# A change to a kernel

A Trainium2 kernel in raw Bass. Each change is traced through the code before it is run; then its result is given, and at the end why.

## The inputs

From the reference program:

~~~python
D_MODEL = 1024
BATCH = 1
SEQ = 128
DEPTH = 1
DEC_BATCH = 1
DEC_SEQ = 256
PAST_LEN = 128
GRID_W = 64
D_CONV = 512
CONV_W = 3
N_GLA_HEADS = 4
HEAD_DK = 128
HEAD_DV = 128
D_GLA_K = N_GLA_HEADS * HEAD_DK
D_GLA_V = N_GLA_HEADS * HEAD_DV
GLA_RANK = 16
GLA_GATE_NORM = 16.0
GLA_CHUNK = 64
N_EXPERTS = 64
TOP_K = 8
D_EXPERT = 256
D_SHARED = 256
ROUTED_SCALE = 2.5
EPS = 1e-6
SPLIT_SIZES = (D_CONV, D_CONV, D_CONV, D_GLA_K, D_GLA_K, D_GLA_V, D_GLA_V, GLA_RANK, GLA_RANK, D_MODEL, D_MODEL)
D_IN_PROJ = sum(SPLIT_SIZES)
kernel_name = "hybrid_diffusion_conv_gla_moe_step"
_drawn_inputs = setup_inputs
def setup_inputs(seed: int = 0) -> dict:
    key = jax.random.key(seed)
    ks = jax.random.split(key, 32)
    nrm = lambda i, shape, s: jax.random.normal(ks[i], shape, jnp.float32) * s
    L = DEPTH
    return {
        "x_prompt": nrm(0, (BATCH, SEQ, D_MODEL), 1.0),
        "x_sample": nrm(1, (DEC_BATCH, DEC_SEQ, D_MODEL), 1.0),
        "state_gla": nrm(2, (DEC_BATCH, DEPTH, 2, N_GLA_HEADS, HEAD_DK, HEAD_DV), 0.5),
        "c": nrm(3, (DEC_BATCH, D_MODEL), 1.0),
        "c_ctx": nrm(4, (D_MODEL,), 1.0),
        "w_mod": nrm(5, (L, D_MODEL, 6 * D_MODEL), 0.5 * D_MODEL ** -0.5),
        "b_mod": nrm(6, (L, 6 * D_MODEL), 0.02),
        "norm1_w": 1.0 + nrm(7, (L, D_MODEL), 0.02),
        "w_in": nrm(8, (L, D_MODEL, D_IN_PROJ), D_MODEL ** -0.5),
        "conv_w": nrm(9, (L, CONV_W, D_CONV), CONV_W ** -0.5),
        "conv_b": nrm(10, (L, D_CONV), 0.02),
        "w_decay": nrm(11, (L, 2, GLA_RANK, D_GLA_K), GLA_RANK ** -0.5),
        "b_decay": nrm(12, (L, 2, D_GLA_K), 0.1),
        "gla_norm_w": 1.0 + nrm(13, (L, N_GLA_HEADS, HEAD_DV), 0.02),
        "w_br_conv": nrm(14, (L, D_CONV, D_MODEL), D_CONV ** -0.5),
        "w_br_gla": nrm(15, (L, D_GLA_V, D_MODEL), D_GLA_V ** -0.5),
        "w_out": nrm(16, (L, D_MODEL, D_MODEL), D_MODEL ** -0.5),
        "norm2_w": 1.0 + nrm(17, (L, D_MODEL), 0.02),
        "w_router": nrm(18, (L, D_MODEL, N_EXPERTS), D_MODEL ** -0.5),
        "b_router": nrm(19, (L, N_EXPERTS), 0.01),
        "w_gate_e": nrm(20, (L, N_EXPERTS, D_MODEL, D_EXPERT), D_MODEL ** -0.5),
        "w_up_e": nrm(21, (L, N_EXPERTS, D_MODEL, D_EXPERT), D_MODEL ** -0.5),
        "w_down_e": nrm(22, (L, N_EXPERTS, D_EXPERT, D_MODEL), D_EXPERT ** -0.5),
        "w_gate_s": nrm(23, (L, D_MODEL, D_SHARED), D_MODEL ** -0.5),
        "w_up_s": nrm(24, (L, D_MODEL, D_SHARED), D_MODEL ** -0.5),
        "w_down_s": nrm(25, (L, D_SHARED, D_MODEL), D_SHARED ** -0.5),
        "final_norm_w": 1.0 + nrm(26, (D_MODEL,), 0.02),
    }
def setup_inputs(seed=0):
    import zlib
    import numpy as np
    out = dict(_drawn_inputs(seed))
    spreads = {}
    factors = {'state_gla': 7.984,
     'conv_b': 21.588,
     'gla_norm_w': 17.115,
     'final_norm_w': 21.423,
     'norm2_w': 4.194}
    for name, (base, spread) in spreads.items():
        noise = np.random.default_rng([zlib.crc32(name.encode()), seed]).standard_normal(out[name].shape)
        drawn = base * np.exp(spread * noise) if base else spread * noise
        out[name] = __import__('jax').numpy.asarray(drawn.astype(out[name].dtype))
    for name, factor in factors.items():
        out[name] = (out[name] * factor).astype(out[name].dtype)
    return out
~~~

## The kernel

This version passes the check below. Parts that the changes do not touch are left out, as marked.

~~~python
from contextlib import ExitStack
import concourse.bass as bass
from concourse import mybir
F32 = mybir.dt.float32
BF16 = mybir.dt.bfloat16
I32 = mybir.dt.int32
U8 = mybir.dt.uint8
ALU = mybir.AluOpType
ACT = mybir.ActivationFunctionType
AX = mybir.AxisListType
P = 128
D = 1024
KT = D // P
CTX = 128
LAT = 256
TOK = CTX + LAT
NT = TOK // P
SEQ_OF = [0, 1, 1]
SLOTS = 96
GRID = 64
DC = 512
CT = DC // P
NH = 4
CHUNK = 64
NCH = TOK // CHUNK
RANK = 16
GATE_NORM = 16.0
NE = 64
TOPK = 8
DE = 256
ROUTED_SCALE = 2.5
EPS = 1e-6
CLAMP = 80.0 * GATE_NORM
C_U, C_GB, C_GC, C_Q, C_K, C_V, C_GO, C_LR = (512 * i for i in range(8))
C_GBC = C_LR + 2 * RANK
C_GBG = C_GBC + D
UNITS = 5
UNIT = 2048
NXS = 4
FAR = 8192.0
SCAN = {0: [0, 1, 2, 3, 4, 5], 1: [1, 0, 5, 4, 3, 2]}
LAST = {0: CHUNK - 1, 1: 0}
MID = {0: CHUNK // 2 - 1, 1: CHUNK // 2}
def plan_units():
    units = [("mod", 0, k) for k in range(KT)]
    for name in ("u", "gc", "gb", "k", "q", "v", "go"):
        units += [(name, i) for i in range(2)]
    for name in ("gbc", "gbg"):
        units += [(name, i) for i in range(4)]
    for g in (1, 2):
        units += [("mod", g, k) for k in range(KT)]
    units += [("wbc", 0), ("wbg", 0), ("wbc", 1), ("wbg", 1)]
    units += [("wo", i) for i in range(4)]
    return units
def plan_jobs():
    jobs = [("mod", 0), ("modT",), ("cols",)]
    jobs += [("xT", k) for k in range(KT)]
    jobs += [("lr",)] + [("z", d, h) for d in range(2) for h in range(NH)]
    for name in ("u", "gc", "gb", "k", "q"):
        jobs += [(name, c) for c in range(CT)]
    jobs += [("v", t) for t in range(NT)]
    jobs += [("go", c) for c in range(CT)]
    jobs += [("kt", d, h) for d in range(2) for h in range(NH)]
    for h in range(NH):
        jobs += [("sc", d, h) for d in range(2)]
        jobs += [("up", d, h, i) for d in range(2) for i in range(2)]
        jobs += [("o", h)]
        if h:
            jobs += [("ss", h - 1)]
    jobs += [("ss", NH - 1)]
    jobs += [("gbc", n) for n in range(KT)] + [("gbg", n) for n in range(KT)]
    for g in (1, 2):
        jobs += [("mod", g)]
    jobs += [("bg1", s, i) for s in range(2) for i in range(2)]
    for n in range(KT):
        jobs += [("mc", n), ("mg", n)]
    jobs += [("out", i, t) for i in range(2) for t in range(NT)]
    jobs += [("bg2", s, i) for s in range(2) for i in range(2)]
    for s in range(2):
        for i in range(2):
            jobs += [("ba", s, i), ("bb", s, i)]
    jobs += [("h2T", k) for k in range(KT)]
    jobs += [("r", t) for t in range(NT)]
    jobs += [("sgu", t) for t in range(NT)]
    jobs += [("pos", t) for t in range(NT)] + [("cnt",)]
    jobs += [("shT", t) for t in range(NT)]
    jobs += [("sy", t, i) for t in range(NT) for i in range(2)]
    return jobs
def program(nc, x_prompt, x_sample, state_gla, c, c_ctx, w_mod, b_mod, norm1_w, w_in, conv_w, conv_b,
            w_decay, b_decay, gla_norm_w, w_br_conv, w_br_gla, w_out, norm2_w, w_router, b_router,
            w_gate_e, w_up_e, w_down_e, w_gate_s, w_up_s, w_down_s, final_norm_w,
            y_prompt, y_sample, new_state):
    units = plan_units()
    unit_at = {u: n for n, u in enumerate(units)}
    jobs = plan_jobs()
    bank_of = {j: n % 8 for n, j in enumerate(jobs)}
    turn_of = {j: n // 8 for n, j in enumerate(jobs)}
    h2_dram = nc.dram_tensor("h2_rows", [TOK, D], F32).ap()
    rows_dram = nc.dram_tensor("expert_rows", [TOK * TOPK, D], F32).ap()
    with ExitStack() as ctx:
        def sem(name):
            return ctx.enter_context(nc.semaphore(name))
        SIZE = 53200
        arena = ctx.enter_context(nc.sbuf_tensor("arena", [P, SIZE], F32))
        banks = [ctx.enter_context(nc.psum_tensor(f"bank{i}", [P, 512], F32)) for i in range(8)]
        top = [0]
        def take(n):
            a = top[0]
            top[0] += n
            assert top[0] <= SIZE, (top[0], SIZE)
            return a
        def at(a, *shape):
            n = 1
            for s in shape:
                n *= s
            v = arena[:, a:a + n]
            if len(shape) == 2:
                return v.rearrange("p (a b) -> p a b", b=shape[1])
            if len(shape) == 3:
                return v.rearrange("p (a b c) -> p a b c", b=shape[1], c=shape[2])
            if len(shape) == 4:
                return v.rearrange("p (a b c d) -> p a b c d", b=shape[1], c=shape[2], d=shape[3])
            return v
# ... lines 124 to 126 left out
        conv_rows = CTX + 2 + (LAT // GRID) * (GRID + 2)
        u_sb = at(a_mix, CT, TOK)
        gated_u = at(a_mix + 1536, CT, conv_rows)
        gb_sb = at(a_mix + 1536 + CT * conv_rows, CT, TOK)
        kT = at(a_mix, NH, TOK)
        qT = at(a_mix + 1536, NH, TOK)
        v_sb = at(a_mix + 3072, NT, DC)
        merged = at(a_mix, KT, TOK)
        y_conv = at(take(1536), CT, TOK)
        y_gla = at(take(1536), NH, TOK)
        rms_o = at(take(1536), NH, TOK)
# ... lines 138 to 176 left out
        def score_tile(n):
            return at(a_x + 3 * NE * n, NT, NE)
# ... lines 179 to 197 left out
        place = at(a_rows + 960, NT, NE)
# ... lines 199 to 207 left out
        before = arena[:, take(64):top[0]].bitcast(BF16)
# ... lines 209 to 221 left out
        scond = at(take(16), 2, KT)
# ... lines 223 to 232 left out
        S = {n: sem(n) for n in sem_names}
# ... lines 234 to 236 left out
        def bank(job):
            return banks[bank_of[job]]
        def full(eng, job):
            eng.wait_ge(bank_full[bank_of[job]], turn_of[job] + 1)
        def drained(eng, job):
            eng.wait_ge(bank_free[bank_of[job]], turn_of[job] + 1)
        def free(ins, job):
            ins.then_inc(bank_free[bank_of[job]], 1)
        w_in0, w_mod0 = w_in[0], w_mod[0]
        w_in_col = {"u": C_U, "gb": C_GB, "gc": C_GC, "q": C_Q, "k": C_K, "v": C_V, "go": C_GO,
                    "gbc": C_GBC, "gbg": C_GBG}
        def last_job(u):
            if u[0] == "mod":
                return ("mod", u[1])
            if u[0] in ("wbc", "wbg"):
                return ("m" + u[0][2], 4 * u[1] + 3)
            if u[0] == "wo":
                return ("out", u[1] // 2, NT - 1)
            if u[0] == "v":
                return ("v", NT - 1)
            return (u[0], 2 * u[1] + 1)
        def unit_source(u):
            if u[0] == "mod":
                return w_mod0[:, u[1] * 2048:(u[1] + 1) * 2048].rearrange("(p k) n -> k p n", k=KT)[u[2]]
            if u[0] in ("wbc", "wbg"):
                w = (w_br_conv if u[0] == "wbc" else w_br_gla)[0]
                return w[:, u[1] * 512:(u[1] + 1) * 512].rearrange("(k p) n -> p k n", p=P)
            if u[0] == "wo":
                return w_out[0][:, u[1] * 256:(u[1] + 1) * 256].rearrange("(k p) n -> p k n", p=P)
            c0 = w_in_col[u[0]] + 256 * u[1]
            return w_in0[:, c0:c0 + 256].rearrange("(k p) n -> p k n", p=P)
        def unit_view(u):
            n = unit_at[u]
            v = ring[:, n % UNITS, :]
            if u[0] == "mod":
                return v
            if u[0] in ("wbc", "wbg"):
                return v.rearrange("p (k n) -> p k n", k=4)
            return v.rearrange("p (k n) -> p k n", k=KT)
# ... lines 276 to 279 left out
        X = []
# ... lines 281 to 285 left out
        def load_expert(eng, x, e, u):
            for n, w in enumerate((w_gate_e, w_up_e)):
                eng.dma_start(expert_w[:, u, UNIT * n:UNIT * n + UNIT].rearrange("p (k f) -> p k f", k=KT),
                              w[0, bass.ds(e, 1)].rearrange("a (k p) f -> p (a k) f", p=P)).then_inc(x["w_in"][u], 16)
            eng.dma_start(expert_w[:, u, 2 * UNIT:3 * UNIT].rearrange("p (k n) -> p k n", k=2),
                          w_down_e[0, bass.ds(e, 1)].rearrange("a (k p) n -> p (a k) n", p=P)).then_inc(x["w_in"][u], 16)
        def is_first(e):
            return isinstance(e, int) and e == 0
        def is_second(e):
            return isinstance(e, int) and e == 1
        def earlier_in(n, e, u, each):
            return (e - u % n) * (each // n)
        def spill(eng, body):
            eng.wait_ge(S["tokens_ready"], 1)
            most = eng.value_load(most_i[0:1, 0:1], min_val=0, max_val=TOK)
            for c in range(1, TOK // SLOTS):
                with eng.If(most > SLOTS * c):
                    body(eng, X[1], c)
        def sp_spill(sp, x, c):
            sp.wait_ge(X[0]["y_done"], NE)
            with sp.Fori(0, NE) as e:
                sp.wait_ge(x["y_done"], e + (1 + NE * (c - 1)))
                load_expert(sp, x, e, 0)
# ... lines 309 to 366 left out
            def link(ins):
                chain["count"] += 1
                ins.then_inc(x["dve_chain"], 1)
                dve.wait_ge(x["dve_chain"], chain["count"])
# ... lines 371 to 381 left out
        def gather_rows(pool, x, b, copied):
            pool.wait_ge(x["index_copied"], copied)
            pool.sem_inc(x["index_seen"], 1)
            pool.indirect_dma_start(out=x_g[b][0:SLOTS, :], out_offset=None, in_=h2_dram,
                                    in_offset=bass.IndirectOffsetOnAxis(ap=current[0:SLOTS, b:b + 1], axis=0),
                                    bounds_check=bound["gather"], oob_is_err=False).then_inc(x["gathered"][b], 16)
        def scatter_rows(pool, x, b, copied):
            pool.wait_ge(x["index_copied"], copied)
            pool.sem_inc(x["index_seen"], 1)
            pool.indirect_dma_start(out=rows_dram,
                                    out_offset=bass.IndirectOffsetOnAxis(ap=current[0:SLOTS, 4 + b:5 + b], axis=0),
                                    in_=y_e[b][0:SLOTS, :], in_offset=None,
                                    bounds_check=bound["scatter"], oob_is_err=False).then_inc(x["scattered"][b], 16)
        bound, chain = {}, {"count": 0}
        def rows_to_features(pe, b):
            for k in range(KT):
                ins = pe.transpose(banks[k // 4][:, P * (k % 4):P * (k % 4) + SLOTS],
                                   x_g[b][0:SLOTS, P * k:P * k + P], ident[0:SLOTS, 0:SLOTS])
            return ins
        def gate_up_products(pe, b, u):
            w = expert_w[:, u, 0:2 * UNIT].rearrange("p (m k f) -> p m k f", m=2, f=DE)
            for m in range(2):
                for f in range(2):
                    c = P * (2 * m + f)
                    for k in range(KT):
                        ins = pe.matmul(banks[2 + b][:, c:c + SLOTS], w[:, m, k, P * f:P * f + P],
                                        x_T[:, b, k, 0:SLOTS], start=(k == 0), stop=(k == KT - 1))
            return ins
        def down_products(pe, b, u):
            w = expert_w[:, u, 2 * UNIT:3 * UNIT].rearrange("p (k n) -> p k n", k=2)
            for k in range(2):
                for i in range(2):
                    ins = pe.matmul(banks[5 + i][0:SLOTS, :], actT_e[:, b, P * k:P * k + SLOTS],
                                    w[:, k, 512 * i:512 * i + 512], start=(k == 0), stop=(k == 1))
            return ins
        def blocks(a):
            return a.rearrange("p (k s) -> p k s", s=P)[:, :, 0:SLOTS]
        def x_copy_source(i):
            return blocks(banks[i][:, :])
        def silu_product(dve, b):
            return dve.tensor_tensor(blocks(actT_e[:, b, :]), blocks(sil_e[:, b, :]),
                                     blocks(banks[2 + b][:, DE:2 * DE]), ALU.mult)
        def silu_of(act, b):
            return act.activation(blocks(sil_e[:, b, :]), blocks(banks[2 + b][:, 0:DE]), ACT.Silu)
        def weighted_a(dve, b, e):
            return dve.tensor_scalar(y_e[b][0:SLOTS, 0:512], banks[5][0:SLOTS, :], wt[0:SLOTS, bass.ds(e, 1)], None,
                                     ALU.mult)
        def weighted_b(act, b, e):
            return act.activation(y_e[b][0:SLOTS, 512:1024], banks[6][0:SLOTS, :], ACT.Copy,
                                  scale=wt[0:SLOTS, bass.ds(e, 1)])
# ... lines 432 to 468 left out
        def pe_experts(pe, x):
            def transpose_x(e, u):
                pe.wait_ge(x["gathered"][u], earlier_in(4, e, u, 16) + 16)
                if not is_first(e):
                    pe.wait_ge(x["xT_a"], e)
                    pe.wait_ge(x["xT_b"], e)
                rows_to_features(pe, u).then_inc(x["xtr_done"], 1)
            def gate_up(e, u):
                pe.wait_ge(x["w_in"][u], earlier_in(4, e, u, 48) + 48)
                pe.wait_ge(x["xT_a"], e + 1)
                pe.wait_ge(x["xT_b"], e + 1)
                if not is_first(e) and not is_second(e):
                    pe.wait_ge(x["act_done"], e - 1)
                gate_up_products(pe, u % 2, u).then_inc(x["gu_done"], 1)
            def down(e, u):
                pe.wait_ge(x["act_done"], e + 1)
                if not is_first(e):
                    pe.wait_ge(x["y_a"], e)
                    pe.wait_ge(x["y_b"], e)
                down_products(pe, u % 2, u).then_inc(x["y_done"], 1)
            transpose_x(0, 0)
            transpose_x(1, 1)
            gate_up(0, 0)
            def step(e, u, gate=True, rows=True):
                if gate:
                    gate_up(e + 1, (u + 1) % 4)
                if rows:
                    transpose_x(e + 2, (u + 2) % 4)
                down(e, u)
# ... lines 498 to 504 left out
        def act_experts(act, x):
            def silu(e, u):
                act.wait_ge(x["gu_done"], e + 1)
                if not is_first(e) and not is_second(e):
                    act.wait_ge(x["act_done"], e - 1)
                silu_of(act, u % 2).then_inc(x["sil_done"], 1)
            def x_half(e, u):
                act.wait_ge(x["xtr_done"], e + 1)
                if not is_first(e) and not is_second(e):
                    act.wait_ge(x["gu_done"], e - 1)
                act.activation(x_T[:, u % 2, 4:8, 0:SLOTS], x_copy_source(1), ACT.Copy)\
                    .then_inc(x["xT_b"], 1)
            def y_half(e, u):
                act.wait_ge(x["y_done"], e + 1)
                if not isinstance(e, int) or e >= 4:
                    act.wait_ge(x["scattered"][u], earlier_in(4, e, u, 16))
                weighted_b(act, u, e).then_inc(x["y_b"], 1)
            x_half(0, 0)
            x_half(1, 1)
            silu(0, 0)
            def step(e, u, gate=True, rows=True):
                if gate:
                    silu(e + 1, (u + 1) % 4)
                if rows:
                    x_half(e + 2, (u + 2) % 4)
                y_half(e, u)
# ... lines 531 to 537 left out
        def dve_experts(dve, x):
            def gated(e, u):
                dve.wait_ge(x["sil_done"], e + 1)
                if not is_first(e) and not is_second(e):
                    dve.wait_ge(x["y_done"], e - 1)
                silu_product(dve, u % 2).then_inc(x["act_done"], 1)
            def x_half(e, u):
                dve.wait_ge(x["xtr_done"], e + 1)
                if not is_first(e) and not is_second(e):
                    dve.wait_ge(x["gu_done"], e - 1)
                dve.tensor_copy(x_T[:, u % 2, 0:4, 0:SLOTS], x_copy_source(0)).then_inc(x["xT_a"], 1)
            def y_half(e, u):
                dve.wait_ge(x["y_done"], e + 1)
                if not isinstance(e, int) or e >= 4:
                    dve.wait_ge(x["scattered"][u], earlier_in(4, e, u, 16))
                weighted_a(dve, u, e).then_inc(x["y_a"], 1)
            x_half(0, 0)
            x_half(1, 1)
            gated(0, 0)
            def step(e, u, gate=True, rows=True):
                if gate:
                    gated(e + 1, (u + 1) % 4)
                if rows:
                    x_half(e + 2, (u + 2) % 4)
                y_half(e, u)
# ... lines 563 to 569 left out
        def pool_experts(pool, link):
# ... lines 571 to 575 left out
            def gather(e, u):
                if not isinstance(e, int) or e >= 4:
                    pool.wait_ge(x["xtr_done"], e - 3)
                pool.tensor_copy(current[:, u:u + 1], gather_i[:, bass.ds(e, 1)]).then_inc(x["index_copied"], 1)
                gather_rows(pool, x, u, copies(e, 0))
            def scatter(e, u):
                pool.wait_ge(x["y_a"], e + 1)
                pool.wait_ge(x["y_b"], e + 1)
                pool.tensor_copy(current[:, 4 + u:5 + u], scatter_i[:, bass.ds(e, 1)]).then_inc(x["index_copied"], 1)
                scatter_rows(pool, x, u, copies(e, 1))
            def copies(e, which):
                if which == 1:
                    if isinstance(e, int):
                        return min(e + 4, NE) + e + 1
                    return 2 * e + 5
                if isinstance(e, int):
                    return e + 1 + max(e - 3, 0)
                return 2 * e - 2
            for u in range(3):
                gather(u, u)
            def step(e, u, rows=True):
                if rows:
                    gather(e + 3, (u + 3) % 4)
                scatter(e, u)
# ... lines 600 to 610 left out
        def vector_part_a(dve, link):
# ... lines 612 to 628 left out
            dve.wait_ge(S["mod_b_in"], 16 * 8)
            def mod_bias(g):
                job = ("mod", g)
                full(dve, job)
                for q in range(4):
                    r = slice(32 * q, 32 * q + 2)
                    ins = dve.tensor_tensor(mod_rows[r, g, :], bank(job)[r, :], mod_rows[r, g, :], ALU.add)
                free(ins, job)
                drained(dve, job)
# ... lines 638 to 655 left out
            for k in range(0, KT, 2):
                job = ("xT", k)
                full(dve, job)
                for s, (a, b) in enumerate(((0, CTX), (CTX, TOK))):
                    ins = dve.tensor_scalar(hT[:, k, a:b], bank(job)[:, a:b], scale1[:, k, s:s + 1],
                                            modT[:, k // 4, k % 4, s:s + 1], ALU.mult, ALU.add)
# ... lines 662 to 680 left out
            def chunks(f, d):
                return f[:, d].rearrange("p h (c t) -> p (h c) t", t=CHUNK)
# ... lines 683 to 697 left out
            def rows_of(a):
                return (a[:, 0:CTX], a[:, CTX + 2:].rearrange("p (r t) -> p r t", t=GRID + 2)[:, :, 0:GRID])
            for n in range(CT):
                job = ("gc", n)
                full(dve, job)
                drained(dve, ("u", n))
# ... lines 704 to 709 left out
                drained(dve, job)
            for n in range(CT):
                line = gated_u[:, n, :]
                w = conv_rows - 2
                link(dve.tensor_scalar(conv_acc[:, 0:w], line[:, 1:w + 1], cols[:, 20 + n:21 + n], cols[:, 28 + n:29 + n],
                                       ALU.mult, ALU.add))
                for tap, off in ((0, 0), (2, 2)):
                    link(dve.scalar_tensor_tensor(out=conv_acc[:, 0:w], in0=line[:, off:off + w],
                                                  scalar=cols[:, 16 + 4 * tap + n:17 + 4 * tap + n],
                                                  in1=conv_acc[:, 0:w], op0=ALU.mult, op1=ALU.add))
                drained(dve, ("gb", n))
                ctx_row, lat_rows = rows_of(conv_acc)
                dve.tensor_tensor(y_conv[:, n, 0:CTX], ctx_row, gb_sb[:, n, 0:CTX], ALU.mult)
                link(dve.tensor_tensor(y_conv[:, n, CTX:TOK].rearrange("p (r t) -> p r t", t=GRID), lat_rows,
                                       gb_sb[:, n, CTX:TOK].rearrange("p (r t) -> p r t", t=GRID), ALU.mult))
            dve.sem_inc(S["conv_done"], 1)
            for d in range(2):
                for n, f in enumerate((tail_f, key_f, qry_f, cum)):
                    dve.wait_ge(S["exp_ready"], 4 * d + n + 1)
                    src, job = (kT, ("k", NH - 1)) if n < 2 else (qT, ("q", NH - 1))
                    drained(dve, job)
                    dve.tensor_tensor(f[:, d], f[:, d], src, ALU.mult).then_inc(S["fac_ready"], 1)
            dve.wait_ge(S["state_in"], 16)
            def norms(h):
                job = ("ss", h)
                full(dve, job)
                ins = dve.tensor_scalar(rms_o[:, h, :], bank(job)[:, 0:TOK], 1.0 / P, EPS, ALU.mult, ALU.add)
                free(ins, job)
                drained(dve, job)
            for h in range(NH):
                for d in range(2):
                    job = ("sc", d, h)
                    full(dve, job)
                    if h >= 2:
                        full(dve, ("o", h - 2))
                    free(dve.copy_predicated(masked[:, h % 2, d, :], mask[d], bank(job)[:, 0:TOK]), job)
                for d in range(2):
                    scan, w = SCAN[d], 4 * d + h
# ... lines 748 to 752 left out
                    def step(out, old, n):
                        return dve.scalar_tensor_tensor(out=out, in0=old, scalar=decay[n], in1=up[n],
                                                        op0=ALU.mult, op1=ALU.add)
# ... lines 756 to 763 left out
                dve.wait_ge(S["sq_ready"], h + 1)
                drained(dve, ("go", h))
                ins = dve.scalar_tensor_tensor(out=y_gla[:, h, :], in0=bank(job)[:, 0:TOK], scalar=cols[:, 32 + h:33 + h],
                                               in1=y_gla[:, h, :], op0=ALU.mult, op1=ALU.mult)
                free(ins, job)
                drained(dve, job)
                if h:
                    norms(h - 1)
            dve.sem_inc(S["state_done"], 1)
            norms(NH - 1)
            dve.sem_inc(S["ro_ready"], 1)
            dve.wait_ge(S["sqrt_ready"], 1)
            link(dve.reciprocal(rms_o, rms_o))
            link(dve.tensor_tensor(y_gla, y_gla, rms_o, ALU.mult))
            dve.sem_inc(S["gla_ready"], 1)
            mod_bias(1)
            mod_bias(2)
            dve.wait_ge(S["norm2_in"], 16 * 4)
            for q in range(2):
                r = slice(32 * q, 32 * q + 2)
                link(dve.scalar_tensor_tensor(out=mod_rows[r, 2, :], in0=mod_rows[r, 2, :], scalar=1.0,
                                              in1=norm2_rows[r, :], op0=ALU.add, op1=ALU.mult))
            dve.sem_inc(S["mod_ready"], 1)
            for n in range(KT):
                job = ("mc", n)
                full(dve, job)
                drained(dve, ("gbc", n))
                ins = dve.tensor_tensor(merged[:, n, :], bank(job)[:, 0:TOK], g_conv[:, n, :], ALU.mult)
                free(ins, job)
                job = ("mg", n)
                full(dve, job)
                drained(dve, ("gbg", n))
# ... lines 796 to 927 left out
        def _(sp):
            for n, u in enumerate(units):
                if n >= UNITS:
                    old = units[n - UNITS]
                    if old[0] == "mod" and old[2] < KT - 1:
                        sp.wait_ge(S["mod_unit_used"], (KT - 1) * old[1] + old[2] + 1)
                    else:
                        full(sp, last_job(old))
                sp.dma_start(unit_view(u), unit_source(u)).then_inc(unit_in[n % UNITS], 16)
            sp.wait_ge(S["state_done"], 1)
            sp.dma_start(new_state[0, 0].rearrange("w h k v -> k (w h) v"), new_st).then_inc(S["out_done"], 16)
# ... lines 939 to 967 left out
            def link(ins):
                count[0] += 1
                ins.then_inc(S["pool_chain"], 1)
                pool.wait_ge(S["pool_chain"], count[0])
# ... lines 972 to 997 left out
        def _(act):
            count = [0]
            def link(ins):
                count[0] += 1
                ins.then_inc(S["act_chain"], 1)
                act.wait_ge(S["act_chain"], count[0])
            act.dma_start(scond[:, 0, :], c_ctx.rearrange("(p k) -> p k", k=KT)).then_inc(S["small_in"], 16)
            act.dma_start(scond[:, 1, :], c.rearrange("b (p k) -> (b p) k", k=KT)).then_inc(S["small_in"], 16)
            act.dma_start(xn[:, 0, :], x_prompt[0]).then_inc(S["x_in"], 16)
            act.dma_start(xn[:, 1:3, :], x_sample[0].rearrange("(t p) d -> p t d", p=P)).then_inc(S["x_in"], 16)
# ... lines 1008 to 1063 left out
            for name, dst, scale in (("k", kT, 1.0), ("q", qT, float(P) ** -0.5)):
                for n in range(CT):
                    full(act, (name, n))
                    free(act.activation(dst[:, n, :], bank((name, n))[:, 0:TOK], ACT.Copy, scale=scale), (name, n))
            for t in range(NT):
                full(act, ("v", t))
                free(act.activation(v_sb[:, t, :], bank(("v", t))[:, :], ACT.Copy), ("v", t))
            for n in range(CT):
                full(act, ("go", n))
                free(act.activation(y_gla[:, n, :], bank(("go", n))[:, 0:TOK], ACT.Silu), ("go", n))
            for d in range(2):
                for h in range(NH):
                    full(act, ("kt", d, h))
                    free(act.activation(k_tail[:, d, h, :], bank(("kt", d, h))[:, 0:TOK], ACT.Copy), ("kt", d, h))
            for h in range(NH):
                full(act, ("o", h))
                if h >= 2:
                    act.wait_ge(bank_full[bank_of[("ss", h - 2)]], turn_of[("ss", h - 2)] + 1)
                act.activation(squares[:, h % 2, :], bank(("o", h))[:, 0:TOK], ACT.Square).then_inc(S["sq_ready"], 1)
            act.wait_ge(S["ro_ready"], 1)
# ... lines 1084 to 1135 left out
                    .then_inc(S["final_sq"], 1)
                act.wait_ge(S["routed_ready"], 2 * t + 2)
                act.activation(stat[:, t + 6:t + 7], stat[:, t:t + 1], ACT.Sqrt).then_inc(S["final_sqrt"], 1)
        @block.tensor
        def _(pe):
            used = [0]
            def arrived(u):
                n = unit_at[u]
                pe.wait_ge(unit_in[n % UNITS], 16 * (n // UNITS + 1))
            def start(job):
                if turn_of[job]:
                    pe.wait_ge(bank_free[bank_of[job]], turn_of[job])
                return bank(job)
            def finish(ins, job):
                ins.then_inc(bank_full[bank_of[job]], 1)
            def modulation(g):
                job = ("mod", g)
                ps = start(job)
                for k in range(KT):
                    u = ("mod", g, k)
                    arrived(u)
                    for q in range(4):
                        ins = pe.matmul(ps[32 * q:32 * q + 2, :], scond[:, :, k], unit_view(u)[:, 512 * q:512 * q + 512],
                                        start=(k == 0), stop=(k == KT - 1))
                    if k == KT - 1:
                        finish(ins, job)
                    else:
                        ins.then_inc(S["mod_unit_used"], 1)
            def project(name, ncols):
                for n in range(ncols):
                    job, u = (name, n), (name, n // 2)
                    ps = start(job)
                    arrived(u)
                    w = unit_view(u)
                    for k in range(KT):
                        ins = pe.matmul(ps[:, 0:TOK], w[:, k, P * (n % 2):P * (n % 2) + P], hT[:, k, :],
                                        start=(k == 0), stop=(k == KT - 1))
                    finish(ins, job)
            pe.wait_ge(S["cond_ready"], 1)
            modulation(0)
            pe.wait_ge(S["consts"], 1)
            pe.wait_ge(S["mod_ready"], 1)
            job = ("modT",)
            ps = start(job)
            for b in range(4):
                ins = pe.transpose(ps[:, P * b:P * b + P], mod_rows[:, 0, P * b:P * b + P], ident)
            finish(ins, job)
            job = ("cols",)
            ps = start(job)
            pe.wait_ge(S["small_in"], 16 * 8)
            finish(pe.transpose(ps[:, 0:44], rows_in[0:44, :], ident[0:44, 0:44]), job)
            pe.wait_ge(S["xn_ready"], 1)
            for k in range(KT):
                job = ("xT", k)
                ps = start(job)
                for t in range(NT):
                    ins = pe.transpose(ps[:, P * t:P * t + P], xn[:, t, P * k:P * k + P], ident)
                finish(ins, job)
            job = ("lr",)
            ps = start(job)
            pe.wait_ge(S["lr_in"], 16)
            for k in range(KT):
                drained(pe, ("xT", k))
                ins = pe.matmul(ps[0:32, 0:TOK], lrw[:, k, :], hT[:, k, :], start=(k == 0), stop=(k == KT - 1))
            finish(ins, job)
            drained(pe, ("lr",))
            pe.wait_ge(S["wd_in"], 32)
            for d in range(2):
                for h in range(NH):
                    job = ("z", d, h)
                    ps = start(job)
                    finish(pe.matmul(ps[:, 0:TOK], wd[0:32, d, P * h:P * h + P], lrT[0:32, :], start=True, stop=True), job)
            for name in ("u", "gc", "gb", "k", "q"):
                project(name, CT)
            for t in range(NT):
                job = ("v", t)
                ps = start(job)
                for i in range(2):
                    arrived(("v", i))
                    w = unit_view(("v", i))
                    for k in range(KT):
                        ins = pe.matmul(ps[:, 256 * i:256 * i + 256], hT[:, k, P * t:P * t + P], w[:, k, :],
                                        start=(k == 0), stop=(k == KT - 1))
                finish(ins, job)
            project("go", CT)
            for d in range(2):
                for h in range(NH):
                    job = ("kt", d, h)
                    ps = start(job)
                    pe.wait_ge(S["fac_ready"], 4 * d + 1)
                    for t in range(NT):
                        ins = pe.transpose(ps[:, P * t:P * t + P], tail_f[:, d, h, P * t:P * t + P], ident)
                    finish(ins, job)
            pe.wait_ge(S["fac_ready"], 8)
            pe.wait_ge(S["state_in"], 16)
            drained(pe, ("v", NT - 1))
            def sums(h):
                job = ("ss", h)
                ps = start(job)
                pe.wait_ge(S["sq_ready"], h + 1)
                finish(pe.matmul(ps[:, 0:TOK], ones, squares[:, h % 2, :], start=True, stop=True), job)
            for h in range(NH):
                for d in range(2):
                    job = ("sc", d, h)
                    ps = start(job)
                    for t in range(NT):
                        ins = pe.matmul(ps[:, P * t:P * t + P], key_f[:, d, h, P * t:P * t + P],
                                        qry_f[:, d, h, P * t:P * t + P], start=True, stop=True)
                    finish(ins, job)
                for d in range(2):
                    drained(pe, ("kt", d, h))
                    for i in range(2):
                        job = ("up", d, h, i)
                        ps = start(job)
                        for ch in sorted(ch for ch in SCAN[d][:5] if ch % 2 == i):
                            r = CHUNK * i
                            ins = pe.matmul(ps[:, P * (ch // 2):P * (ch // 2) + P],
                                            k_tail[r:r + CHUNK, d, h, P * (ch // 2):P * (ch // 2) + P],
                                            v_sb[r:r + CHUNK, ch // 2, P * h:P * h + P], start=True, stop=True)
                        finish(ins, job)
                job = ("o", h)
                ps = start(job)
                for d in range(2):
                    drained(pe, ("sc", d, h))
                    for t in range(NT):
                        pe.matmul(ps[:, P * t:P * t + P], v_sb[:, t, P * h:P * h + P],
                                  masked[:, h % 2, d, P * t:P * t + P],
                                  start=(d == 0 and t == 0), stop=False, skip_group_check=True)
                for d in range(2):
                    for i in range(2):
                        drained(pe, ("up", d, h, i))
                    scan = SCAN[d]
                    w = 4 * d + h
                    starts = [(scan[1], states[:, w, 0, :]), (scan[2], state0[:, w, :]), (scan[3], states[:, w, 1, :]),
                              (scan[4], states[:, w, 2, :]), (scan[5], states[:, w, 3, :])]
                    for n, (ch, st) in enumerate(starts):
                        ins = pe.matmul(ps[:, CHUNK * ch:CHUNK * ch + CHUNK], st,
                                        cum[:, d, h, CHUNK * ch:CHUNK * ch + CHUNK],
                                        start=False, stop=(d == 1 and n == 4), skip_group_check=True)
                finish(ins, job)
                if h:
                    sums(h - 1)
            sums(NH - 1)
            project("gbc", KT)
            project("gbg", KT)
            for g in (1, 2):
                modulation(g)
            pe.wait_ge(S["mod_ready"], 2)
            for s in range(2):
                for i in range(2):
                    job = ("bg1", s, i)
                    ps = start(job)
                    finish(pe.matmul(ps[:, :], sel[32 * i:32 * i + 2, s, :], mod_rows[32 * i:32 * i + 2, 1, :],
                                     start=True, stop=True), job)
            pe.wait_ge(S["gla_ready"], 1)
            for n in range(KT):
                for name, y in (("c", y_conv), ("g", y_gla)):
                    job, u = ("m" + name, n), ("wb" + name, n // 4)
                    ps = start(job)
                    arrived(u)
                    w = unit_view(u)
                    for k in range(CT):
                        ins = pe.matmul(ps[:, 0:TOK], w[:, k, P * (n % 4):P * (n % 4) + P], y[:, k, :],
                                        start=(k == 0), stop=(k == CT - 1))
                    finish(ins, job)
            pe.wait_ge(S["merged_ready"], 1)
            for i in range(2):
                for t in range(NT):
                    job = ("out", i, t)
                    ps = start(job)
                    for j in range(2):
                        u = ("wo", 2 * i + j)
                        arrived(u)
                        w = unit_view(u)
                        for k in range(KT):
                            ins = pe.matmul(ps[:, 256 * j:256 * j + 256], merged[:, k, P * t:P * t + P], w[:, k, :],
                                            start=(k == 0), stop=(k == KT - 1))
                    finish(ins, job)
            for s in range(2):
                for i in range(2):
                    job = ("bg2", s, i)
                    ps = start(job)
                    r = 32 * (2 + i)
                    finish(pe.matmul(ps[:, :], sel[r:r + 2, s, :], mod_rows[r:r + 2, 2, :], start=True, stop=True), job)
            for s in range(2):
                for i in range(2):
                    job = ("ba", s, i)
                    ps = start(job)
                    r = 32 * i
                    finish(pe.matmul(ps[:, :], sel[r:r + 2, s, :], mod_rows[r:r + 2, 2, :], start=True, stop=True), job)
                    job = ("bb", s, i)
                    ps = start(job)
                    r = 32 * (2 + i)
                    finish(pe.matmul(ps[:, :], sel[r:r + 2, s, :], mod_rows[r:r + 2, 1, :], start=True, stop=True), job)
            pe.wait_ge(S["h2_ready"], 1)
            for k in range(KT):
                job = ("h2T", k)
                ps = start(job)
                for t in range(NT):
                    ins = pe.transpose(ps[:, P * t:P * t + P], h2[:, t, P * k:P * k + P], ident)
                finish(ins, job)
            for k in (KT - 2, KT - 1):
                drained(pe, ("h2T", k))
            pe.wait_ge(S["router_in"], 32)
            for t in range(NT):
                job = ("r", t)
                ps = start(job)
                for k in range(KT):
                    ins = pe.matmul(ps[:, 0:NE], hT[:, k, P * t:P * t + P], wr[:, k, :], start=(k == 0), stop=(k == KT - 1))
                finish(ins, job)
            pe.wait_ge(S["shared_in"], 48)
            for t in range(NT):
                job = ("sgu", t)
                ps = start(job)
                for k in range(KT):
                    ins = pe.matmul(ps[:, :], hT[:, k, P * t:P * t + P],
                                    shared_w[:, 0:2, DE * k:DE * k + DE], start=(k == 0), stop=(k == KT - 1))
                finish(ins, job)
            pe.wait_ge(S["chosen_ready"], 1)
            for t in range(NT):
                job = ("pos", t)
                ps = start(job)
                for u in range(t):
                    pe.matmul(ps[:, 0:NE], ones_b, chosen_b[:, u, :], start=(u == 0), stop=False)
                finish(pe.matmul(ps[:, 0:NE], before, chosen_b[:, t, :], start=(t == 0), stop=True), job)
            job = ("cnt",)
            ps = start(job)
            for t in range(NT):
                ins = pe.matmul(ps[:, 0:NE], ones_b, chosen_b[:, t, :], start=(t == 0), stop=(t == NT - 1))
            finish(ins, job)
            for t in range(NT):
                job = ("shT", t)
# ... lines 1368 to 1387 left out
        def _(dve):
            count = [0]
            def link(ins):
                count[0] += 1
                ins.then_inc(S["dve_chain"], 1)
                dve.wait_ge(S["dve_chain"], count[0])
            vector_part_a(dve, link)
            vector_part_b(dve, link)
_INS = ["x_prompt", "x_sample", "state_gla", "c", "c_ctx", "w_mod", "b_mod", "norm1_w", "w_in", "conv_w", "conv_b",
        "w_decay", "b_decay", "gla_norm_w", "w_br_conv", "w_br_gla", "w_out", "norm2_w", "w_router", "b_router",
        "w_gate_e", "w_up_e", "w_down_e", "w_gate_s", "w_up_s", "w_down_s", "final_norm_w"]
_OUTS = [((1, CTX, D), "float32"), ((1, LAT, D), "float32"), ((1, 1, 2, NH, P, P), "float32")]
def kernel(**inputs):
# ... lines 1401 to 1406 left out
    for name in _INS:
        a = _np.ascontiguousarray(inputs[name])
        arrays[f"in_{name}_dram"] = a
        args.append(nc.dram_tensor(f"in_{name}_dram", a.shape, _mybir.dt.from_np(a.dtype), kind="ExternalInput").ap())
    for i, (shape, dtype) in enumerate(_OUTS):
        dt = _mybir.dt.from_np(_np.dtype(dtype))
        args.append(nc.dram_tensor(f"out_{i}_dram", shape, dt, kind="ExternalOutput").ap())
# ... lines 1414 to 1417 left out
~~~

## The check

Each version is built for the chip and then run in the instruction-level simulator with its race detector on. The run must end, and the outputs must be finite and agree with the reference within bounds. A version can fail by a data race, a semaphore race, a deadlock, NaN or inf, wrong values, a read of memory that it has not written, or a refusal by the build. The simulator fills memory that was never written with NaN and refuses most reads of bytes that still belong to an earlier tile.

## Change 1, to the kernel above

~~~diff
--- before.py
+++ after.py
@@ -41,14 +41,18 @@
 SCAN = {0: [0, 1, 2, 3, 4, 5], 1: [1, 0, 5, 4, 3, 2]}
 LAST = {0: CHUNK - 1, 1: 0}
 MID = {0: CHUNK // 2 - 1, 1: CHUNK // 2}
+def mods_after(unit):
+    places = [("u", 0), ("u", 1), ("gc", 0), ("gc", 1), ("gc", 1), ("gb", 0), ("gb", 1), ("gb", 1),
+              ("k", 0), ("k", 1), ("k", 1), ("q", 0), ("q", 1), ("q", 1), ("v", 1), ("v", 1)]
+    return [("mod", 1 + n // KT, n % KT) for n, place in enumerate(places) if place == unit]
 def plan_units():
     units = [("mod", 0, k) for k in range(KT)]
     for name in ("u", "gc", "gb", "k", "q", "v", "go"):
-        units += [(name, i) for i in range(2)]
+        for i in range(2):
+            units += [(name, i)]
+            units += mods_after((name, i))
     for name in ("gbc", "gbg"):
         units += [(name, i) for i in range(4)]
-    for g in (1, 2):
-        units += [("mod", g, k) for k in range(KT)]
     units += [("wbc", 0), ("wbg", 0), ("wbc", 1), ("wbg", 1)]
     units += [("wo", i) for i in range(4)]
     return units
@@ -69,8 +73,6 @@
             jobs += [("ss", h - 1)]
     jobs += [("ss", NH - 1)]
     jobs += [("gbc", n) for n in range(KT)] + [("gbg", n) for n in range(KT)]
-    for g in (1, 2):
-        jobs += [("mod", g)]
     jobs += [("bg1", s, i) for s in range(2) for i in range(2)]
     for n in range(KT):
         jobs += [("mc", n), ("mg", n)]
@@ -93,8 +95,13 @@
     units = plan_units()
     unit_at = {u: n for n, u in enumerate(units)}
     jobs = plan_jobs()
-    bank_of = {j: n % 8 for n, j in enumerate(jobs)}
-    turn_of = {j: n // 8 for n, j in enumerate(jobs)}
+    bank_of, turn_of = {("mod", 1): 6, ("mod", 2): 7}, {("mod", 1): 0, ("mod", 2): 0}
+    taken = [0] * 6 + [1] * 2
+    early = jobs.index(("go", CT - 1)) + 1
+    for n, j in enumerate(jobs):
+        bank_of[j] = n % 6 if n < early else (n - early) % 8
+        turn_of[j] = taken[bank_of[j]]
+        taken[bank_of[j]] += 1
     h2_dram = nc.dram_tensor("h2_rows", [TOK, D], F32).ap()
     rows_dram = nc.dram_tensor("expert_rows", [TOK * TOPK, D], F32).ap()
     with ExitStack() as ctx:
@@ -723,12 +730,14 @@
                 link(dve.tensor_tensor(y_conv[:, n, CTX:TOK].rearrange("p (r t) -> p r t", t=GRID), lat_rows,
                                        gb_sb[:, n, CTX:TOK].rearrange("p (r t) -> p r t", t=GRID), ALU.mult))
             dve.sem_inc(S["conv_done"], 1)
+            mod_bias(1)
             for d in range(2):
                 for n, f in enumerate((tail_f, key_f, qry_f, cum)):
                     dve.wait_ge(S["exp_ready"], 4 * d + n + 1)
                     src, job = (kT, ("k", NH - 1)) if n < 2 else (qT, ("q", NH - 1))
                     drained(dve, job)
                     dve.tensor_tensor(f[:, d], f[:, d], src, ALU.mult).then_inc(S["fac_ready"], 1)
+            mod_bias(2)
             dve.wait_ge(S["state_in"], 16)
             def norms(h):
                 job = ("ss", h)
@@ -776,8 +785,6 @@
             link(dve.reciprocal(rms_o, rms_o))
             link(dve.tensor_tensor(y_gla, y_gla, rms_o, ALU.mult))
             dve.sem_inc(S["gla_ready"], 1)
-            mod_bias(1)
-            mod_bias(2)
             dve.wait_ge(S["norm2_in"], 16 * 4)
             for q in range(2):
                 r = slice(32 * q, 32 * q + 2)
@@ -1148,19 +1155,17 @@
                 return bank(job)
             def finish(ins, job):
                 ins.then_inc(bank_full[bank_of[job]], 1)
-            def modulation(g):
-                job = ("mod", g)
-                ps = start(job)
-                for k in range(KT):
-                    u = ("mod", g, k)
-                    arrived(u)
-                    for q in range(4):
-                        ins = pe.matmul(ps[32 * q:32 * q + 2, :], scond[:, :, k], unit_view(u)[:, 512 * q:512 * q + 512],
-                                        start=(k == 0), stop=(k == KT - 1))
-                    if k == KT - 1:
-                        finish(ins, job)
-                    else:
-                        ins.then_inc(S["mod_unit_used"], 1)
+            def modulation(u):
+                job, k = ("mod", u[1]), u[2]
+                ps = bank(job) if k else start(job)
+                arrived(u)
+                for q in range(4):
+                    ins = pe.matmul(ps[32 * q:32 * q + 2, :], scond[:, :, k], unit_view(u)[:, 512 * q:512 * q + 512],
+                                    start=(k == 0), stop=(k == KT - 1), skip_group_check=True)
+                if k == KT - 1:
+                    finish(ins, job)
+                else:
+                    ins.then_inc(S["mod_unit_used"], 1)
             def project(name, ncols):
                 for n in range(ncols):
                     job, u = (name, n), (name, n // 2)
@@ -1171,8 +1176,12 @@
                         ins = pe.matmul(ps[:, 0:TOK], w[:, k, P * (n % 2):P * (n % 2) + P], hT[:, k, :],
                                         start=(k == 0), stop=(k == KT - 1))
                     finish(ins, job)
+                    if n % 2:
+                        for m in mods_after(u):
+                            modulation(m)
             pe.wait_ge(S["cond_ready"], 1)
-            modulation(0)
+            for k in range(KT):
+                modulation(("mod", 0, k))
             pe.wait_ge(S["consts"], 1)
             pe.wait_ge(S["mod_ready"], 1)
             job = ("modT",)
@@ -1217,6 +1226,9 @@
                         ins = pe.matmul(ps[:, 256 * i:256 * i + 256], hT[:, k, P * t:P * t + P], w[:, k, :],
                                         start=(k == 0), stop=(k == KT - 1))
                 finish(ins, job)
+            for i in range(2):
+                for m in mods_after(("v", i)):
+                    modulation(m)
             project("go", CT)
             for d in range(2):
                 for h in range(NH):
@@ -1278,8 +1290,6 @@
             sums(NH - 1)
             project("gbc", KT)
             project("gbg", KT)
-            for g in (1, 2):
-                modulation(g)
             pe.wait_ge(S["mod_ready"], 2)
             for s in range(2):
                 for i in range(2):
~~~

### Trace

1. The hunks in order.
 - `mods_after` is new. It lists sixteen places, for units `("mod",1,0..7)` and then `("mod",2,0..7)`.
 - `plan_units` weaves those sixteen units among u..v and drops them after gbg. It touches the five ring slots and `unit_in`.
 - `plan_jobs` drops jobs `("mod",1)` and `("mod",2)`.
 - `bank_of` and `turn_of` are rebuilt. Those two jobs get banks 6 and 7 at turn 0, early jobs use banks 0-5, later jobs use all eight. This touches `bank_full` and `bank_free`.
 - On DVE, `mod_bias(1)` moves to after `conv_done` and `mod_bias(2)` to after the `fac_ready` loop. Both leave the place after `gla_ready`.
 - On PE, `modulation(u)` handles one unit at a time. It is called from `project`, for g=0, and after the v jobs. The old calls after gbg go.

2. Does PE consume units in the order SP loads them? The places are u0, u1, gc0, gc1, gc1, gb0, gb1, gb1 for g=1, and k0, k1, k1, q0, q1, q1, v1, v1 for g=2.
 - The first units are mod0 0..7 (n=0..7), u0 (8), mod1,0 (9), u1 (10), mod1,1 (11), gc0 (12).
 - `project` runs job n=1, then `if n % 2:` with u=("u",0) gives mod1,0. n=3 gives mod1,1. That is the same order.
 - For v, the units are v0, v1, mod2,6, mod2,7. The v jobs use v0 and v1, and the loop over i gives nothing for v0 and both mods for v1. The orders agree.

3. Are ring slots released on the right count?
 - SP at n=14 (slot 4) replaces n=9, mod1,0, with `(KT - 1) * old[1] + old[2] + 1` = 7+0+1 = 8. PE has made seven increments in g=0 and the eighth at mod1,0.
 - A middle one, mod1,6, asks for 14, which is g=1's seventh increment. mod2,0 asks for 15.
 - mod1,7 and mod2,7 use `full(sp, last_job(old))`, so `bank_full[6]` or `bank_full[7]` at 1, set by `finish` at k=7.
 - v0 and v1 both release on ("v",2), and they sit in different slots with mod2,6 and mod2,7 behind, so all four fit in five slots.
 - The total stays 8+14+16+8+4+4 = 54, so the final wo units keep slots 0..3.

4. Bank counts.
 - Early jobs: mod0 (0), modT, cols, xT 3-10, lr 11, z 12-19, u 20-23, gc 24-27, gb 28-31, k 32-35, q 36-39, v 40-42, go 43-46. So `early` = 47.
 - Banks 0-4 take eight jobs and bank 5 takes seven (5, 11, ..., 41). `taken` counts each one, so ("kt",0,0) on bank 0 has turn 8 and ("kt",1,1) on bank 5 has turn 7.
 - ("kt",1,2) on bank 6 and ("kt",1,3) on bank 7 have turn 1, because `taken` starts at 1 there. `start` waits `bank_free[6] >= 1` and `bank_free[7] >= 1`, each met only by a `mod_bias` free.
 - Each bank has one open turn at a time, so no other increment can meet these waits.

5. Can PE and DVE wait on each other round the moved `mod_bias` calls?
 - `mod_bias(1)` waits `bank_full[6] >= 1`. PE reaches mod1,7 after gb3. The conv loop already waited `drained(dve, ("gb", n))`, so gb3 was issued, and PE then needs only unit arrivals.
 - PE's start of gb3 (31) needs gc1 (25) drained, which DVE did before conv.
 - `mod_bias(2)` comes after the fac loop. PE's mod2,7 follows v2 (42), which needs q0 (36) freed by ACT. ACT's k, q and v copies shown wait only on their banks. An unseen line before them may wait on `conv_done`, which DVE posts before `mod_bias(1)`.
 - PE at kt7 needs `mod_bias(2)`, which waits on nothing later than v. The fac loop needs `exp_ready`, ("k",3) and ("q",3), all before kt. No cycle shows here.

6. Does the narrower run-ahead of six banks close a cycle early on?
 - xT5 (8) now needs cols (2) drained, where xT7 (10) needed it before. xT4 (7) needs modT (1). z6 (18) needs z0 (12).
 - A drainer that takes cols only after its xT copies would block. The lines that drain modT, cols, lr and z are left out.
 - The printed parts show in-order drains: xT even on DVE in the order k=0, 2, 4, 6. `scale1` and `modT`, read by xT, already need modT drained.
 - For gc, DVE waits `drained(dve, ("u", n))`, and u3 (23) is issued well before gc3 (27).
 - No cycle appears in printed lines; the cols drain stays unknown.

7. Does accumulation survive being spread over many other groups?
 - For k=0, `start` is set for each q, on rows 32q..32q+1. The Trainium skill's PSUM page says `first_mm` clears the bank's bits only on the quadrants written. The four q groups sit in four quadrants, so none clears another.
 - Banks 6 and 7 hold nothing else until both biases are added: early jobs use `n % 6`, and kt6 and kt7 wait on the free.
 - So k=1..7 add onto the right partial sums. `skip_group_check=True` concerns the group check only.
 - DVE reads only after k=7's finish. Matmuls complete in program order, so one increment covers all four q outputs.

8. Are the operands of the earlier work written?
 - `scond` is covered by `cond_ready`, waited for before mod 0.
 - The bias rows are covered by `dve.wait_ge(S["mod_b_in"], 16 * 8)`, which precedes the definition of `mod_bias`.
 - Rows g=1 and g=2 are disjoint from `mod_rows[:, 0]`, which modT transposes.
 - The later `scalar_tensor_tensor` on `mod_rows[r, 2, :]` reads the result of `mod_bias(2)`, and that function ends with `drained(dve, job)`, a real wait.

9. What order goes with the removed block?
 - `mod_ready` = 2 used to follow the modulation that came after gbc and gbg. Now `mod_ready` = 2 no longer waits for a modulation after gbg.
 - Printed readers: PE waits for it itself, after gbg in its own order, before bg1.
 - DVE's next writes, `merged[:, n, :]`, follow `full` on mc and `drained` on gbc. They overwrite kT, qT and v_sb, whose PE reads end before gbc. The order holds.

10. Do two engines meet in a bank under the new map? Every PE write goes through `start`, with the free of the previous turn, and every drain through `full`. Later modulation units use `bank(job)` without a wait, in a bank nobody else touches. The expert phase uses fixed banks, and its entry waits are partly left out; no guess is made.

11. Forecast: no fault was found. The riskiest new access is the long-open accumulation in banks 6 and 7, closed by `bank_of[j] = n % 6 if n < early` and `taken = [0] * 6 + [1] * 2`. The remaining doubt is a hidden drain order in the six-bank stretch or a hidden count of bank turns. The version should pass.

Verdict before the run: it passes the check (chance of passing: 82 in 100).

### Result

The version passed the check. It also gave the right result on a Trainium2 chip.

## Why change 1 passed

A near version deadlocked:

~~~text
DeadlockException: Deadlock detected!
simulate(): machine quiescent with 11 timeline(s) still parked — deadlock:
  Core 0: PE waits for ACT, ACT waits for PE.
  The program has branches, so an instruction said to be still to come may never run.
  Core 0: PE is stuck at I-1801 (EventSemaphore, just before kernel.py:1239): bank_free6 (Sem170) is 0 and must be >= 1. ACT I-904 (Activation, kernel.py:1084) would add 1, but ACT is stuck at it; 15 more instructions would add to it.
[cut]
~~~

From that version to this one:

~~~diff
--- before.py
+++ after.py
@@ -731,4 +731,5 @@
                                        gb_sb[:, n, CTX:TOK].rearrange("p (r t) -> p r t", t=GRID), ALU.mult))
             dve.sem_inc(S["conv_done"], 1)
+            mod_bias(1)
             for d in range(2):
                 for n, f in enumerate((tail_f, key_f, qry_f, cum)):
@@ -737,4 +738,5 @@
                     drained(dve, job)
                     dve.tensor_tensor(f[:, d], f[:, d], src, ALU.mult).then_inc(S["fac_ready"], 1)
+            mod_bias(2)
             dve.wait_ge(S["state_in"], 16)
             def norms(h):
@@ -784,6 +786,4 @@
             link(dve.tensor_tensor(y_gla, y_gla, rms_o, ALU.mult))
             dve.sem_inc(S["gla_ready"], 1)
-            mod_bias(1)
-            mod_bias(2)
             dve.wait_ge(S["norm2_in"], 16 * 4)
             for q in range(2):
~~~

The easiest place to break is the DVE position of the two biases. `bank_of` now gives `("mod", 1)` bank 6 and `("mod", 2)` bank 7, and `taken = [0] * 6 + [1] * 2` puts the next users, `("kt",1,2)` and `("kt",1,3)`, at turn 1. PE's `start` therefore waits for `bank_free` of at least 1, and only the `free` in `mod_bias` can give that first count. This rule comes from the code.

In the passing version `mod_bias(1)` follows `conv_done`, and `mod_bias(2)` follows the `fac_ready` loop. DVE reaches both before it waits for any `sc` job, which PE issues after every `kt`.

The near version keeps both calls after `gla_ready`. DVE must first pass `full(dve, job)` for `("sc", d, h)`, and PE cannot issue that while it is parked at `("kt",1,2)`. The message fits: `bank_free6` is 0 and must be >= 1. The instruction it names, ACT I-904, is likely the later drain of that same `kt` job, itself waiting for PE. The missing first increment is likely DVE's, which the PE/ACT pair does not show.

With only `mod_bias(2)` left late, the same stop at `bank_free` of bank 7 follows from the code (not run).

The trace in hindsight. Steps 4 and 5 decided it: the turn-1 waits of `("kt",1,2)` and `("kt",1,3)`, met only by a `mod_bias` that DVE reaches in time.

Step 7 is false in "until both biases are added": bank 6 waits for `mod_bias(1)` alone and may be reused before `mod_bias(2)`. Step 9 is false in "They overwrite kT, qT and v_sb": `merged` holds 8 x 384 = 3072 floats and `v_sb` starts at `a_mix + 3072`; the printed reads of `kT` and `qT` are DVE's in the factor loop.

Step 11 ranks the accumulation as riskiest, while the near run broke on the bias position. Steps 5, 6 and 10 rested partly on left-out lines; the result settles for this program that the `cols` drain and `exp_ready` close no cycle.

To carry over. When a PSUM job is moved earlier and its bank is handed to later jobs by a counted free, check that the engine which frees it reaches that free before any wait on work the producer issues after the bank's next use.
